# A change to a kernel

A Trainium2 kernel in Tile. Each change is traced through the code before it is run; then its result is given, and at the end why.

## The inputs

From the reference program:

~~~python
D_MODEL = 1024
BATCH = 1
SEQ = 1024
DEPTH = 1
CHUNK = 64
N_META = 16
N_HEADS = 8
HEAD_DIM = 64
V_HEAD_DIM = 2 * HEAD_DIM
ATT_QK = N_HEADS * 2 * HEAD_DIM
ATT_V = N_HEADS * V_HEAD_DIM
CONV_CH = D_MODEL
CONV_K = 31
D_FF = 2816
FFN_CONV_K = 3
QB = 128
NEG_INF = -1e30
IN_COLS = 2 * ATT_QK + ATT_V + 2 * CONV_CH + 2 * D_MODEL
kernel_name = "hybrid_diffattn_conformer_conv_stream_block"
_drawn_inputs = setup_inputs
def setup_inputs(seed: int = 0) -> dict:
    key = jax.random.key(seed)
    ks = jax.random.split(key, 24)
    f32 = jnp.float32
    nrm = lambda k, shape, scale: (jax.random.normal(k, shape, f32) * scale)
    gain = lambda k, shape: 1.0 + 0.05 * jax.random.normal(k, shape, f32)
    L = DEPTH
    return {
        "x": nrm(ks[0], (BATCH, SEQ, D_MODEL), 1.0),
        "meta_tokens": nrm(ks[1], (N_META, D_MODEL), 0.5),
        "norm_mix_w": gain(ks[2], (L, D_MODEL)),
        "w_in": nrm(ks[3], (L, D_MODEL, IN_COLS), D_MODEL ** -0.5),
        "lambda_q1": nrm(ks[4], (L, HEAD_DIM), 0.1),
        "lambda_k1": nrm(ks[5], (L, HEAD_DIM), 0.1),
        "lambda_q2": nrm(ks[6], (L, HEAD_DIM), 0.1),
        "lambda_k2": nrm(ks[7], (L, HEAD_DIM), 0.1),
        "subln_w": gain(ks[8], (L, V_HEAD_DIM)),
        "conv_dw_w": nrm(ks[9], (L, CONV_K, CONV_CH), CONV_K ** -0.5),
        "conv_dw_b": nrm(ks[10], (L, CONV_CH), 0.02),
        "conv_ln_w": gain(ks[11], (L, CONV_CH)),
        "conv_ln_b": nrm(ks[12], (L, CONV_CH), 0.02),
        "w_conv_out": nrm(ks[13], (L, CONV_CH, D_MODEL), CONV_CH ** -0.5),
        "w_out": nrm(ks[14], (L, D_MODEL, D_MODEL), D_MODEL ** -0.5),
        "norm_ffn_w": gain(ks[15], (L, D_MODEL)),
        "w_up": nrm(ks[16], (L, D_MODEL, 2 * D_FF), D_MODEL ** -0.5),
        "ffn_dw_w": nrm(ks[17], (L, FFN_CONV_K, 2 * D_FF), FFN_CONV_K ** -0.5),
        "ffn_dw_b": nrm(ks[18], (L, 2 * D_FF), 0.02),
        "w_down": nrm(ks[19], (L, D_FF, D_MODEL), D_FF ** -0.5),
        "norm_final_w": gain(ks[20], (D_MODEL,)),
    }
def setup_inputs(seed=0):
    import zlib
    import numpy as np
    out = dict(_drawn_inputs(seed))
    spreads = {}
    factors = {'lambda_k1': 4.194,
     'lambda_q2': 4.465,
     'conv_dw_b': 4.839,
     'conv_ln_w': 2.966,
     'conv_ln_b': 8.0,
     'ffn_dw_b': 4.263,
     'subln_w': 3.628,
     'norm_ffn_w': 2.941}
    for name, (base, spread) in spreads.items():
        noise = np.random.default_rng([zlib.crc32(name.encode()), seed]).standard_normal(out[name].shape)
        drawn = base * np.exp(spread * noise) if base else spread * noise
        out[name] = __import__('jax').numpy.asarray(drawn.astype(out[name].dtype))
    for name, factor in factors.items():
        out[name] = (out[name] * factor).astype(out[name].dtype)
    return out
~~~

## The kernel

This version passes the check below. Lines that stand in the diff are not repeated here, as marked.

~~~python
from contextlib import ExitStack
import concourse.bass as bass
import concourse.tile as tile
from concourse import mybir
from concourse._compat import with_exitstack
from concourse.masks import make_identity
F32 = mybir.dt.float32
F32R = mybir.dt.float32r
AF = mybir.ActivationFunctionType
ALU = mybir.AluOpType
AX = mybir.AxisListType
PSUM = bass.MemoryType.PSUM
DRAM = bass.MemoryType.DRAM
P = 128
D = 1024
KT = 8
T = 1040
NM = 16
T0 = 14
TN = T - T0
S = 1024
H = 8
HD = 64
CK = 31
FT = 22
LAMBDA_INIT = 0.2
CH_ALL = [(0, 348), (348, 346), (694, 346)]
CH_OUT = [(14, 342), (356, 342), (698, 342)]
NEG = -1e30
@with_exitstack
def trunk_kernel(
    ctx: ExitStack,
    tc: tile.TileContext,
    xT: bass.AP,
    w_in: bass.AP,
    w_co: bass.AP,
    w_o: bass.AP,
    w_up: bass.AP,
    w_dn: bass.AP,
    lam4: bass.AP,
    pvec: bass.AP,
    dww: bass.AP,
    fdw: bass.AP,
    fdb: bass.AP,
# ... lines 45 to 56 stand in the diff
    nc.gpsimd.memset(ones, 1.0)
    ident = const([P, P], "ident")
    make_identity(nc, ident)
    eps6 = const([P, 1], "eps6")
    nc.gpsimd.memset(eps6, 1e-6)
    eps5 = const([P, 1], "eps5")
    nc.gpsimd.memset(eps5, 1e-5)
    def load_w(src):
        raw = wpool.tile([P, KT * P], F32, tag="wraw", name="wraw", bufs=2)
        nc.sync.dma_start(raw, src)
        hi = wpool.tile([P, KT, P], F32R, tag="whi", name="whi", bufs=3)
        lo = wpool.tile([P, KT, P], F32R, tag="wlo", name="wlo", bufs=3)
        rv = raw.rearrange("p (k c) -> p k c", k=KT)
        nc.scalar.copy(hi, rv)
        nc.vector.tensor_tensor(out=lo, in0=rv, in1=hi.bitcast(F32), op=ALU.subtract)
        return hi, lo
    def mm3(ps, lh, ll, rh, rl, start, stop):
        nc.tensor.matmul(ps, lh, rh, start=start, stop=False)
        nc.tensor.matmul(ps, lh, rl, start=False, stop=False)
# ... lines 76 to 96 stand in the diff
            for k in range(0, KT, 2):
                nc.sync.dma_start(xr[:, k:k + 2, :n], xT[:, k:k + 2, o:o + n])
            if pv is None:
                pv = const([P, 49], "pv")
                nc.sync.dma_start(pv, pvec)
                first_w = [load_w(w_in[32]), load_w(w_in[24]), load_w(w_in[40])]
            ss = bank("ss")
            for k in range(KT):
                sq = xp.tile([P, 348], F32, tag="sq", name="sq", bufs=3)
                nc.scalar.activation(sq[:, :n], xr[:, k, :n], AF.Square)
                nc.tensor.matmul(ss[:, :n], ones, sq[:, :n], start=k == 0, stop=k == KT - 1)
            rs = xp.tile([P, 348], F32, tag="rs", name="rs")
            rstd(rs[:, :n], ss[:, :n], eps6, D)
            for k in range(KT):
                xn = xp.tile([P, 348], F32, tag="xn", name="xn", bufs=3)
                nc.vector.scalar_tensor_tensor(
                    out=xn[:, :n], in0=xr[:, k, :n], scalar=pv[:, k:k + 1], in1=rs[:, :n],
                    op0=ALU.mult, op1=ALU.mult)
                nc.scalar.copy(xh[:, k, o:o + n], xn[:, :n])
# ... lines 116 to 129 stand in the diff
    lam_s = const([P, 2], "lam_s")
    nc.vector.tensor_reduce(out=lam_s, in_=lam_p, axis=AX.X, op=ALU.add)
    nc.scalar.activation(lam_s, lam_s, AF.Exp)
    neglam = const([P, 1], "neglam")
    nc.vector.tensor_tensor(out=neglam, in0=lam_s[:, 1:2], in1=lam_s[:, 0:1], op=ALU.subtract)
# ... lines 135 to 168 stand in the diff
        acc = sp.tile([P, TN], F32, tag="acc", name="acc", bufs=1)
        nc.scalar.activation(acc, u[:, CK - 1:CK - 1 + TN], AF.Identity,
                             bias=dw_b[:, i:i + 1], scale=taps[:, i, CK - 1:CK])
        for k in range(CK - 1):
            nc.vector.scalar_tensor_tensor(
                out=acc, in0=u[:, k:k + TN], scalar=taps[:, i, k:k + 1], in1=acc,
                op0=ALU.mult, op1=ALU.add)
# ... lines 176 to 182 stand in the diff
            nc.scalar.copy(vt[:, o:o + n], ps[:, :n])
# ... lines 184 to 190 stand in the diff
            pv3 = ps.rearrange("p (c e) -> p c e", c=4)
# ... lines 192 to 233 stand in the diff
                    scores(ps[:, m, :max(L, 256)], m, q, 0, max(L, 256), *qk)
# ... lines 235 to 241 stand in the diff
                    n = L // 2 if L <= 1024 else 392
                    ps = ps_s.tile([P, 2, 512], F32, tag="s", name="ps_s")
                    for c in range(2):
                        scores(ps[:, c, :n], m, q, c * n, n, *qk)
                    if L <= 1024:
                        nc.vector.memset(ps[0:HD, 1, n - HD:n], NEG)
                        nc.vector.tensor_reduce(out=mx[:, m:m + 1], in_=ps[:, :, :n], axis=AX.XY,
# ... lines 249 to 255 stand in the diff
                                                op=ALU.max, negate=True)
# ... lines 257 to 280 stand in the diff
            ml = ap.tile([NM, 2 * P], F32R, tag="ml", name="ml", bufs=2)
            nc.scalar.copy(mh, pt[:NM, :2 * P])
# ... lines 283 to 289 stand in the diff
                        dst = pt[:, (2 * kk + c) * P:(2 * kk + c + 1) * P]
                        if kt <= 2 * g + c:
                            nc.tensor.transpose(dst, a[c][:, NM + kt * P:NM + (kt + 1) * P], ident)
                        else:
                            nc.vector.memset(dst, 0.0)
                ah = ap.tile([P, 512], F32R, tag="ah", name="ah", bufs=4)
                al = ap.tile([P, 512], F32R, tag="al", name="al", bufs=4)
                nc.scalar.copy(ah, pt)
                nc.vector.tensor_tensor(out=al, in0=pt, in1=ah.bitcast(F32), op=ALU.subtract)
                for kk in range(2):
                    kt = 2 * b + kk
                    sl = slice(2 * P * kk, 2 * P * kk + 2 * P)
                    mm3(po[:, :2 * P], vh[:, kt, :], vl[:, kt, :], ah[:, sl], al[:, sl],
                        False, kt == 2 * g + 1)
            sl = slice(2 * P * g, 2 * P * g + 2 * P)
            nc.scalar.activation(osq[:, sl], po[:, :2 * P], AF.Square)
            nc.scalar.activation(os[:, sl], po[:, :2 * P], AF.Copy, scale=subs)
        ps = ps_s.tile([P, 2, 512], F32, tag="s", name="ps_ss")
        for c in range(2):
            nc.tensor.matmul(ps[:, c, :], ones, osq[:, 512 * c:512 * c + 512], start=True, stop=True)
# ... lines 310 to 345 stand in the diff
            r = slice(HD * m, HD * m + HD)
            nc.tensor.matmul(ps[0:2, m, h * NM:(h + 1) * NM], qm[r, h, T0:NM], km[r, h, :], start=True, stop=True)
    s2 = ps[0:2, :, 0:H * NM].rearrange("p m (h k) -> p m h k", k=NM)
    m2 = const([2, 2, H, 1], "m2")
    e2 = const([2, 2, H, NM], "e2")
    full = [2, 2, H, NM]
    nc.vector.tensor_reduce(out=m2, in_=s2, axis=AX.X, op=ALU.max)
    nc.vector.tensor_tensor(out=e2, in0=s2, in1=m2.to_broadcast(full), op=ALU.subtract)
    nc.scalar.activation(e2, e2, AF.Exp)
    nc.vector.tensor_reduce(out=m2, in_=e2, axis=AX.X, op=ALU.add)
    nc.vector.reciprocal(m2, m2)
    nc.vector.tensor_tensor(out=e2, in0=e2, in1=m2.to_broadcast(full), op=ALU.mult)
# ... lines 358 to 486 stand in the diff
        g = g[:, 0:S]
        nc.scalar.activation(g, u[:, 2:2 + S], AF.Identity, bias=fb[:, ct:ct + 1], scale=fw[:, ct, 2:3])
        for k in range(2):
            nc.vector.scalar_tensor_tensor(out=g, in0=u[:, k:k + S], scalar=fw[:, ct, k:k + 1], in1=g,
                                           op0=ALU.mult, op1=ALU.add)
        return g
    GRP = 2
    NG = FT // GRP
    for gi in range(NG):
        acts = []
        for p in range(GRP * gi, GRP * gi + GRP):
            g = up(p)
            nc.scalar.activation(g, g, AF.Silu)
            v = up(FT + p)
            nc.vector.tensor_tensor(out=g, in0=g, in1=v, op=ALU.mult)
            ah = fp.tile([P, S], F32R, tag="ah", name="fah", bufs=3)
            al = fp.tile([P, S], F32R, tag="al", name="fal", bufs=3)
            split(ah, al, g)
            wr = wpool.tile([P, KT * P], F32, tag="wraw", name="wraw", bufs=2)
            nc.sync.dma_start(wr, w_dn[p])
            wh = fp.tile([P, KT * P], F32R, tag="dh", name="dh", bufs=3)
            wl = fp.tile([P, KT * P], F32R, tag="dl", name="dl", bufs=3)
            split(wh, wl, wr)
            acts.append((ah, al, wh, wl))
# ... lines 511 to 524 stand in the diff
                    nc.tensor.matmul(ss, ones, sq[:, :512], start=ct == 0, stop=ct == KT - 1)
                rs = fp.tile([P, TN], F32, tag="up", name="frs", bufs=4)
                rstd(rs[:, :512], ss, eps6, D)
                for ct in range(KT):
                    h = h1[:, ct, 2 + 512 * c:2 + 512 * c + 512]
                    nc.vector.scalar_tensor_tensor(out=h, in0=h, scalar=norm_fin[:, ct:ct + 1], in1=rs[:, :512],
                                                   op0=ALU.mult, op1=ALU.mult)
                    nc.sync.dma_start(out[:, ct, s], h)
def kernel(x, meta_tokens, norm_mix_w, w_in, lambda_q1, lambda_k1, lambda_q2, lambda_k2,
           subln_w, conv_dw_w, conv_dw_b, conv_ln_w, conv_ln_b, w_conv_out, w_out,
           norm_ffn_w, w_up, ffn_dw_w, ffn_dw_b, w_down, norm_final_w):
    import numpy as np
    import concourse.bacc as bacc
    from concourse.bass_utils import run_bass_kernel_spmd
    def cols(w):
        k, n = w.shape
        return np.ascontiguousarray(
            w.reshape(k // P, P, n // P, P).transpose(2, 1, 0, 3).reshape(n // P, P, k))
    def per_part(v):
        return np.ascontiguousarray(np.moveaxis(v.reshape(*v.shape[:-1], -1, P), (-1, -2), (0, 1)))
    A = np.asarray
    h = np.concatenate([A(meta_tokens), A(x)[0]], axis=0)
    lam = np.stack([A(lambda_q1)[0], A(lambda_q2)[0], A(lambda_k1)[0], A(lambda_k2)[0]])
    pvec = np.concatenate(
        [per_part(A(v).reshape(-1)) for v in
         (norm_mix_w, norm_ffn_w, norm_final_w, conv_ln_w, conv_ln_b, conv_dw_b, subln_w)], axis=1)
    ins = {
        "xT": np.ascontiguousarray(h.T.reshape(KT, P, T).transpose(1, 0, 2)),
        "w_in": cols(A(w_in)[0]),
        "w_co": cols(A(w_conv_out)[0]),
        "w_o": cols(A(w_out)[0]),
        "w_up": cols(A(w_up)[0]),
        "w_dn": np.ascontiguousarray(A(w_down)[0].reshape(FT, P, D)),
        "lam4": np.ascontiguousarray(np.broadcast_to(lam, (P, 4, HD))),
        "pvec": np.ascontiguousarray(pvec),
        "dww": per_part(A(conv_dw_w)[0]),
        "fdw": per_part(A(ffn_dw_w)[0]),
        "fdb": per_part(A(ffn_dw_b)[0]),
    }
    nc = bacc.Bacc("TRN2", target_bir_lowering=False, num_devices=1)
    arrays, args = {}, []
    for name, a in ins.items():
        arrays[f"in_{name}_dram"] = a
        args.append(nc.dram_tensor(f"in_{name}_dram", a.shape, mybir.dt.from_np(a.dtype), kind="ExternalInput").ap())
    args.append(nc.dram_tensor("out_dram", (P, KT, S), F32, kind="ExternalOutput").ap())
    with tile.TileContext(nc) as tc:
        trunk_kernel(tc, *args)
    r = run_bass_kernel_spmd(nc, [arrays], core_ids=[0])
    o = r.results[0]["out_dram"]
    return np.ascontiguousarray(o.transpose(1, 0, 2).reshape(D, S).T).reshape(1, S, D)
~~~

## The check

Each version is built for the chip and then run in the instruction-level simulator with its race detector on. The run must end, and the outputs must be finite and agree with the reference within bounds. A version can fail by a data race, a semaphore race, a deadlock, NaN or inf, wrong values, a read of memory that it has not written, or a refusal by the build. The simulator fills memory that was never written with NaN and refuses most reads of bytes that still belong to an earlier tile. Tile gives a tile its slot at its first write; tiles of one tag take their slots in the order in which the code first writes them, while other ready work may be reordered; a deadlock over slots is found when the kernel is built.

## Change 1, to the kernel above

~~~diff
--- before.py
+++ after.py
@@ -45,12 +45,13 @@
     out: bass.AP,
 ):
     nc = tc.nc
-    cpool = ctx.enter_context(tc.tile_pool(name="cpool", bufs=1))
-    wpool = ctx.enter_context(tc.tile_pool(name="wpool", bufs=1))
+    cpool = ctx.enter_context(tc.tile_pool(name="cpool", bufs=1, reuse_waits="tile"))
+    wpool = ctx.enter_context(tc.tile_pool(name="wpool", bufs=1, reuse_waits="tile"))
     dpool = ctx.enter_context(tc.tile_pool(name="dpool", bufs=1, space=DRAM))
     def const(shape, name, dt=F32):
         return cpool.tile(shape, dt, tag=name, name=name)
     conv_d = [dpool.tile([P, TN], F32, tag=f"conv_d{i}", name=f"conv_d{i}") for i in range(H)]
+    sga_d = [dpool.tile([P, TN], F32, tag=f"sga_d{i}", name=f"sga_d{i}") for i in range(H)]
     matt_d = [dpool.tile([P, S], F32, tag=f"matt_d{i}", name=f"matt_d{i}") for i in range(H)]
     sgc_d = [dpool.tile([P, TN], F32, tag=f"sgc_d{i}", name=f"sgc_d{i}") for i in range(H)]
     ones = const([P, P], "ones")
@@ -76,21 +77,26 @@
         nc.tensor.matmul(ps, ll, rh, start=False, stop=stop)
     def proj(ps, w, xh, xl, o, n):
         for k in range(KT):
-            mm3(ps, w[0][:, k, :], w[1][:, k, :], xh[:, k, o:o + n], xl[:, k, o:o + n],
+            lo = xl[k] if isinstance(xl, list) else xl[:, k, :]
+            mm3(ps, w[0][:, k, :], w[1][:, k, :], xh[:, k, o:o + n], lo[:, o:o + n],
                 k == 0, k == KT - 1)
     def rstd(dst, src, eps, n):
         nc.scalar.activation(dst, src, AF.Ln, bias=eps, scale=1.0 / n)
         nc.scalar.activation(dst, dst, AF.Exp, scale=-0.5)
     pa = ctx.enter_context(ExitStack())
-    xnp = pa.enter_context(tc.tile_pool(name="xnp", bufs=1))
-    sp = pa.enter_context(tc.tile_pool(name="sp", bufs=1))
-    ps_s = pa.enter_context(tc.tile_pool(name="ps_s", bufs=2, space=PSUM))
-    ps_m = pa.enter_context(tc.tile_pool(name="ps_m", bufs=4, space=PSUM))
+    xnp = pa.enter_context(tc.tile_pool(name="xnp", bufs=1, side="right", reuse_waits="tile"))
+    ps_m = ctx.enter_context(tc.tile_pool(name="ps_m", bufs=2, space=PSUM))
+    pt_a = ctx.enter_context(ExitStack())
+    sp = pt_a.enter_context(tc.tile_pool(name="sp", bufs=1, reuse_waits="tile"))
+    ps_s = pt_a.enter_context(tc.tile_pool(name="ps_s", bufs=2, space=PSUM))
+    ps_t = pt_a.enter_context(tc.tile_pool(name="ps_t", bufs=1, space=PSUM))
     xh = xnp.tile([P, KT, T], F32R, tag="xh", name="xh")
     xl = xnp.tile([P, KT, T], F32R, tag="xl", name="xl")
     def bank(name, parts=P):
         return ps_m.tile([P, 512], F32, tag="bank", name=name)
-    with tc.tile_pool(name="xp", bufs=2) as xp:
+    def tbank(name, tag="pt"):
+        return ps_t.tile([P, 512], F32, tag=tag, name=name)
+    with tc.tile_pool(name="xp", bufs=2, reuse_waits="tile") as xp:
         pv = None
         for ci, (o, n) in enumerate(CH_ALL):
             xr = xp.tile([P, KT, 348], F32, tag="xr", name="xr")
@@ -116,14 +122,14 @@
                 nc.vector.tensor_tensor(out=xl[:, k, o:o + n], in0=xn[:, :n],
                                         in1=xh[:, k, o:o + n].bitcast(F32), op=ALU.subtract)
     norm_ffn, norm_fin, ln_w, ln_b, dw_b = (pv[:, 8 * i:8 * i + 8] for i in range(1, 6))
-    taps = const([P, KT, CK], "taps")
+    taps = xnp.tile([P, KT, CK], F32, tag="taps", name="taps")
     nc.sync.dma_start(taps, dww)
     nc.vector.tensor_scalar(taps, taps, 0.5, None, op0=ALU.mult)
     fw = const([P, 2 * FT, 3], "fw")
     nc.sync.dma_start(fw, fdw)
     fb = const([P, 2 * FT], "fb")
     nc.sync.dma_start(fb, fdb)
-    lam_in = sp.tile([P, 4, HD], F32, tag="tb", name="lam_in", bufs=1)
+    lam_in = sp.tile([P, 4, HD], F32, tag="vt", name="lam_in", bufs=1)
     nc.sync.dma_start(lam_in, lam4)
     lam_p = lam_in[:, 0:2, :]
     nc.vector.tensor_tensor(out=lam_p, in0=lam_p, in1=lam_in[:, 2:4, :], op=ALU.mult)
@@ -135,34 +141,31 @@
     nc.vector.tensor_scalar(neglam, neglam, -LAMBDA_INIT, None, op0=ALU.add)
     subs = const([P, 1], "subs")
     nc.vector.tensor_scalar(subs, pv[:, 48:49], 0.5 * (1.0 - LAMBDA_INIT), None, op0=ALU.mult)
-    qm = const([P, H, NM], "qm")
-    km = const([P, H, NM], "km")
-    vm = sp.tile([NM, H, P], F32, tag="vm", name="vm")
-    gm = const([P, H, 2], "gm")
-    mm_meta = const([P, H, 2], "mm_meta")
-    def att_gate(i):
-        w = first_w[2] if i == 0 else load_w(w_in[40 + i])
-        tg = sp.tile([P, TN], F32, tag="tg", name="tg", bufs=2)
-        def part(o, n):
+    qm = xnp.tile([P, H, NM], F32, tag="qm", name="qm")
+    km = xnp.tile([P, H, NM], F32, tag="km", name="km")
+    vm = xnp.tile([P, H, NM], F32, tag="vm", name="vm")
+    def gate(w, dst):
+        for o, n in CH_OUT:
             ps = bank("ps_g")
             proj(ps[:, :n], w, xh, xl, o, n)
-            nc.scalar.activation(tg[:, o - T0:o - T0 + n], ps[:, :n], AF.Tanh, scale=0.5)
-        return tg, part
+            tg = xnp.tile([P, 342], F32, tag="tg", name="tg", bufs=2)
+            nc.scalar.activation(tg, ps[:, :n], AF.Tanh, scale=0.5)
+            nc.sync.dma_start(dst[:, o - T0:o - T0 + n], tg)
     def glu(i):
         wb = first_w[0] if i == 0 else load_w(w_in[32 + i])
         wa = first_w[1] if i == 0 else load_w(w_in[24 + i])
-        tb = sp.tile([P, T], F32, tag="tb", name="tb", bufs=1)
         u = sp.tile([P, CK - 1 - T0 + T], F32, tag="u", name="u", bufs=1)
         z = CK - 1 - T0
         nc.gpsimd.memset(u[:, 0:z], 0.0)
         def part(o, n):
             ps = bank("ps_b")
             proj(ps[:, :n], wb, xh, xl, o, n)
-            nc.scalar.activation(tb[:, o:o + n], ps[:, :n], AF.Tanh, scale=0.5)
+            tb = sp.tile([P, 348], F32, tag="tb", name="tb", bufs=2)
+            nc.scalar.activation(tb[:, :n], ps[:, :n], AF.Tanh, scale=0.5)
             ps = bank("ps_a")
             proj(ps[:, :n], wa, xh, xl, o, n)
             nc.vector.scalar_tensor_tensor(
-                out=u[:, z + o:z + o + n], in0=tb[:, o:o + n], scalar=1.0, in1=ps[:, :n],
+                out=u[:, z + o:z + o + n], in0=tb[:, :n], scalar=1.0, in1=ps[:, :n],
                 op0=ALU.add, op1=ALU.mult)
         return u, part
     def conv(i, u):
@@ -176,7 +179,7 @@
         nc.sync.dma_start(conv_d[i], acc)
     def qkv(i):
         wv = load_w(w_in[16 + i])
-        vt = sp.tile([P, T], F32, tag="tb", name="vt", bufs=1)
+        vt = sp.tile([P, T], F32, tag="vt", name="vt", bufs=1)
         for o, n in CH_ALL:
             ps = bank("ps_v")
             proj(ps[:, :n], wv, xh, xl, o, n)
@@ -184,7 +187,7 @@
         vh = sp.tile([P, H + 1, P], F32R, tag="vh", name="vh", bufs=1)
         vl = sp.tile([P, H + 1, P], F32R, tag="vl", name="vl", bufs=1)
         for b in range(2):
-            ps = bank("ps_vt")
+            ps = tbank("ps_vt")
             for c in range(4):
                 t = 4 * b + c
                 nc.tensor.transpose(ps[:, c * P:(c + 1) * P], vt[:, NM + t * P:NM + (t + 1) * P], ident)
@@ -192,42 +195,55 @@
             nc.scalar.copy(vh[:, 4 * b:4 * b + 4, :], pv3)
             nc.vector.tensor_tensor(out=vl[:, 4 * b:4 * b + 4, :], in0=pv3,
                                     in1=vh[:, 4 * b:4 * b + 4, :].bitcast(F32), op=ALU.subtract)
-        ps = bank("ps_vm")
+        ps = tbank("ps_vm")
         nc.tensor.transpose(ps[:NM, 0:P], vt[:, 0:NM], ident)
-        nc.scalar.copy(vm[:, i, :], ps[:NM, 0:P])
-        nc.gpsimd.tensor_copy(vh[:NM, H, :], vm[:, i, :])
-        nc.gpsimd.tensor_tensor(out=vl[:NM, H, :], in0=vm[:, i, :],
+        nc.gpsimd.tensor_copy(vm[:, i, :], vt[:, 0:NM])
+        nc.scalar.copy(vh[:NM, H, :], ps[:NM, 0:P])
+        nc.vector.tensor_tensor(out=vl[:NM, H, :], in0=ps[:NM, 0:P],
                                 in1=vh[:NM, H, :].bitcast(F32), op=ALU.subtract)
-        res = []
-        for nm, col, scale in (("k", 8, 1.0), ("q", 0, HD ** -0.5)):
-            w = load_w(w_in[col + i])
-            hi = sp.tile([P, T], F32R, tag=nm + "h", name=nm + "h", bufs=1)
-            lo = sp.tile([P, T], F32R, tag=nm + "l", name=nm + "l", bufs=1)
-            for o, n in (CH_ALL if nm == "k" else CH_OUT):
-                ps = bank("ps_" + nm)
-                proj(ps[:, :n], w, xh, xl, o, n)
-                nc.scalar.activation(hi[:, o:o + n], ps[:, :n], AF.Copy, scale=scale)
+        w = load_w(w_in[8 + i])
+        kh = [sp.tile([P, T], F32R, tag=f"kh{m}", name=f"kh{m}", bufs=1) for m in range(2)]
+        kl = [sp.tile([P, T], F32R, tag=f"kl{m}", name=f"kl{m}", bufs=1) for m in range(2)]
+        R = [slice(0, HD), slice(HD, P)]
+        for o, n in CH_ALL:
+            ps = bank("ps_k")
+            proj(ps[:, :n], w, xh, xl, o, n)
+            for m in range(2):
+                nc.scalar.copy(kh[m][R[m], o:o + n], ps[R[m], :n])
+                nc.vector.tensor_tensor(out=kl[m][R[m], o:o + n], in0=ps[R[m], :n],
+                                        in1=kh[m][R[m], o:o + n].bitcast(F32), op=ALU.subtract)
+        for m in range(2):
+            nc.sync.dma_start(kh[m][R[1 - m], :].bitcast(F32), kh[m][R[m], :].bitcast(F32))
+            nc.sync.dma_start(kl[m][R[1 - m], :].bitcast(F32), kl[m][R[m], :].bitcast(F32))
+            nc.gpsimd.tensor_tensor(out=km[R[m], i, :], in0=kh[m][R[m], 0:NM].bitcast(F32),
+                                    in1=kl[m][R[m], 0:NM].bitcast(F32), op=ALU.add)
+        w = load_w(w_in[i])
+        sc = HD ** -0.5
+        q = [sp.tile([P, T], F32R, tag=f"q{m}", name=f"q{m}", bufs=1) for m in range(2)]
+        for o, n in CH_OUT:
+            ps = bank("ps_q")
+            proj(ps[:, :n], w, xh, xl, o, n)
+            if o == T0:
+                nc.scalar.activation(qm[:, i, T0:NM], ps[:, 0:2], AF.Copy, scale=sc)
+            for m in range(2):
+                nc.scalar.activation(q[m][R[m], o:o + n], ps[R[m], :n], AF.Copy, scale=sc)
                 nc.vector.scalar_tensor_tensor(
-                    out=lo[:, o:o + n], in0=ps[:, :n], scalar=scale,
-                    in1=hi[:, o:o + n].bitcast(F32), op0=ALU.mult, op1=ALU.subtract)
-            c = T0 if nm == "q" else 0
-            nc.gpsimd.tensor_tensor(out=(qm if nm == "q" else km)[:, i, c:NM],
-                                    in0=hi[:, c:NM].bitcast(F32),
-                                    in1=lo[:, c:NM].bitcast(F32), op=ALU.add)
-            res += [hi, lo]
-        return vh, vl, *res
-    def scores(ps, m, q, k0, n, kh, kl, qh, ql):
-        r = slice(HD * m, HD * m + HD)
-        mm3(ps, qh[r, q:q + P], ql[r, q:q + P], kh[r, k0:k0 + n], kl[r, k0:k0 + n], True, True)
-    def attention(h, tg, vh, vl, kh, kl, qh, ql):
+                    out=q[m][R[1 - m], o:o + n], in0=ps[R[m], :n], scalar=sc,
+                    in1=q[m][R[m], o:o + n].bitcast(F32), op0=ALU.mult, op1=ALU.subtract)
+        return vh, vl, kh, kl, q
+    def scores(ps, m, q0, k0, n, kh, kl, q):
+        qs = q[m][:, q0:q0 + P]
+        nc.tensor.matmul(ps, qs, kh[m][:, k0:k0 + n], start=True, stop=False)
+        nc.tensor.matmul(ps, qs, kl[m][:, k0:k0 + n], start=False, stop=True)
+    def attention(h, vh, vl, kh, kl, qq):
         os = sp.tile([P, S], F32, tag="os", name="os", bufs=1)
         osq = sp.tile([P, S], F32, tag="osq", name="osq", bufs=1)
         def probs(j):
             q, L = NM + P * j, NM + P * (j + 1)
-            qk = (kh, kl, qh, ql)
+            qk = (kh, kl, qq)
             mx = ap.tile([P, 4], F32, tag="mx", name="mx", bufs=3)
             sm = ap.tile([P, 4], F32, tag="sm", name="sm", bufs=3)
-            p = ap.tile([P, 2, T], F32, tag="p", name="p", bufs=3)
+            p = [ap.tile([P, T], F32, tag=f"p{m}", name=f"p{m}", bufs=3 - m) for m in range(2)]
             if L <= 512:
                 ps = ps_s.tile([P, 2, 512], F32, tag="s", name="ps_s")
                 for m in range(2):
@@ -235,7 +251,7 @@
                 nc.vector.memset(ps[0:HD, :, L - HD:L], NEG)
                 nc.vector.tensor_reduce(out=mx[:, 0:2], in_=ps[:, :, :L], axis=AX.X, op=ALU.max, negate=True)
                 for m in range(2):
-                    nc.scalar.activation(p[:, m, :L], ps[:, m, :L], AF.Exp, bias=mx[:, m:m + 1],
+                    nc.scalar.activation(p[m][:, :L], ps[:, m, :L], AF.Exp, bias=mx[:, m:m + 1],
                                          accum_out=sm[:, m:m + 1])
             else:
                 for m in range(2):
@@ -249,7 +265,7 @@
                                                 op=ALU.max, negate=True)
                     else:
                         r = L - 2 * n
-                        p2 = bank("ps_s2")
+                        p2 = tbank("ps_s2")
                         scores(p2[:, :r], m, q, 2 * n, r, *qk)
                         nc.vector.memset(p2[0:HD, r - HD:r], NEG)
                         nc.vector.tensor_reduce(out=mx[:, 2:3], in_=ps[:, :, :n], axis=AX.XY,
@@ -257,24 +273,24 @@
                         nc.vector.tensor_reduce(out=mx[:, 3:4], in_=p2[:, :r], axis=AX.X,
                                                 op=ALU.max, negate=True)
                         nc.vector.tensor_tensor(out=mx[:, m:m + 1], in0=mx[:, 2:3], in1=mx[:, 3:4], op=ALU.min)
-                    nc.scalar.activation(p[:, m, :2 * n].rearrange("p (c n) -> p c n", c=2), ps[:, :, :n],
+                    nc.scalar.activation(p[m][:, :2 * n].rearrange("p (c n) -> p c n", c=2), ps[:, :, :n],
                                          AF.Exp, bias=mx[:, m:m + 1], accum_out=sm[:, m:m + 1])
                     if L > 1024:
-                        nc.scalar.activation(p[:, m, 2 * n:L], p2[:, :r], AF.Exp, bias=mx[:, m:m + 1],
+                        nc.scalar.activation(p[m][:, 2 * n:L], p2[:, :r], AF.Exp, bias=mx[:, m:m + 1],
                                              accum_out=sm[:, 2 + m:3 + m])
                 if L > 1024:
                     nc.vector.tensor_tensor(out=sm[:, 0:2], in0=sm[:, 0:2], in1=sm[:, 2:4], op=ALU.add)
             rc = ap.tile([P, 2], F32, tag="rc", name="rc", bufs=3)
             nc.vector.reciprocal(rc, sm[:, 0:2])
             nc.vector.tensor_tensor(out=rc[:, 1:2], in0=rc[:, 1:2], in1=neglam, op=ALU.mult)
-            nc.scalar.activation(p[:, 0, :L], p[:, 0, :L], AF.Copy, scale=rc[:, 0:1])
-            nc.vector.scalar_tensor_tensor(out=p[:, 0, :L], in0=p[:, 1, :L], scalar=rc[:, 1:2],
-                                           in1=p[:, 0, :L], op0=ALU.mult, op1=ALU.add)
-            return p[:, 0, :]
+            nc.scalar.activation(p[0][:, :L], p[0][:, :L], AF.Copy, scale=rc[:, 0:1])
+            nc.vector.scalar_tensor_tensor(out=p[0][:, :L], in0=p[1][:, :L], scalar=rc[:, 1:2],
+                                           in1=p[0][:, :L], op0=ALU.mult, op1=ALU.add)
+            return p[0]
         for g in range(H // 2):
             a = [probs(2 * g), probs(2 * g + 1)]
-            po = bank("po")
-            pt = bank("pt")
+            po = tbank("po", "po")
+            pt = tbank("pt")
             for c in range(2):
                 nc.tensor.transpose(pt[:NM, c * P:(c + 1) * P], a[c][:, 0:NM], ident)
             mh = ap.tile([NM, 2 * P], F32R, tag="mh", name="mh", bufs=2)
@@ -283,7 +299,7 @@
             nc.vector.tensor_tensor(out=ml, in0=pt[:NM, :2 * P], in1=mh.bitcast(F32), op=ALU.subtract)
             mm3(po[:, :2 * P], vh[:NM, H, :], vl[:NM, H, :], mh, ml, True, False)
             for b in range(g + 1):
-                pt = bank("pt")
+                pt = tbank("pt")
                 for kk in range(2):
                     kt = 2 * b + kk
                     for c in range(2):
@@ -310,36 +326,22 @@
         rs = osq.rearrange("p (c n) -> p c n", c=2)
         rstd(rs, ps, eps6, P)
         nc.vector.tensor_tensor(out=os, in0=os, in1=osq, op=ALU.mult)
-        nc.vector.scalar_tensor_tensor(out=os, in0=tg[:, 2:], scalar=1.0, in1=os, op0=ALU.add, op1=ALU.mult)
         nc.sync.dma_start(matt_d[h], os)
-    prev = None
+    ap = None
     for i in range(H):
-        tg, gpart = att_gate(i)
-        u, upart = glu(i)
-        if i == 0:
-            ap = pa.enter_context(tc.tile_pool(name="ap", bufs=1))
-            for c in range(3):
-                upart(*CH_ALL[c])
-                if c > 0:
-                    gpart(*CH_OUT[c - 1])
-            gpart(*CH_OUT[2])
+        if i > 0:
+            u, upart = glu(i)
+            for o, n in CH_ALL:
+                upart(o, n)
+            gate(load_w(w_in[40 + i]), sga_d[i])
         else:
-            for c in range(3):
-                upart(*CH_ALL[c])
-            for c in range(3):
-                gpart(*CH_OUT[c])
-        nc.gpsimd.tensor_copy(gm[:, i, :], tg[:, 0:2])
+            u, upart = glu(i)
+            for o, n in CH_ALL:
+                upart(o, n)
+            gate(first_w[2], sga_d[i])
+            ap = pt_a.enter_context(tc.tile_pool(name="ap", bufs=1, reuse_waits="tile"))
         conv(i, u)
-        hd = qkv(i)
-        attention(i, tg, *hd)
-    for i in range(H):
-        w = load_w(w_in[48 + i])
-        tg = sp.tile([P, TN], F32, tag="tg", name="tg", bufs=2)
-        for o, n in CH_OUT:
-            ps = bank("ps_gc")
-            proj(ps[:, :n], w, xh, xl, o, n)
-            nc.scalar.activation(tg[:, o - T0:o - T0 + n], ps[:, :n], AF.Tanh, scale=0.5)
-        nc.sync.dma_start(sgc_d[i], tg)
+        attention(i, *qkv(i))
     ps = ps_s.tile([P, 2, 512], F32, tag="s", name="ps_ms")
     for m in range(2):
         for h in range(H):
@@ -358,129 +360,149 @@
     a2 = const([2, H, NM], "a2")
     nc.vector.scalar_tensor_tensor(out=a2, in0=e2[:, 1], scalar=neglam[0:2], in1=e2[:, 0],
                                    op0=ALU.mult, op1=ALU.add)
-    ps = bank("ps_mt")
+    ps = tbank("ps_mt")
     for h in range(H):
         nc.tensor.transpose(ps[:NM, 2 * h:2 * h + 2], a2[:, h, :], ident[0:2, 0:2])
     a2t = const([NM, H, 2], "a2t")
     nc.vector.tensor_copy(a2t, ps[:NM, 0:2 * H].rearrange("p (h c) -> p h c", c=2))
-    ps = bank("ps_mo")
+    vmt = ap.tile([NM, H, P], F32, tag="p0", name="vmt", bufs=3)
+    for b in range(2):
+        ps = tbank("ps_mv")
+        for c in range(4):
+            nc.tensor.transpose(ps[:NM, c * P:(c + 1) * P], vm[:, 4 * b + c, :], ident)
+        nc.vector.tensor_copy(vmt[:, 4 * b:4 * b + 4, :], ps[:NM].rearrange("p (h e) -> p h e", e=P))
+    ps = tbank("ps_mo")
     for h in range(H):
-        nc.tensor.matmul(ps[:, 2 * h:2 * h + 2], vm[:, h, :], a2t[:, h, :], start=True, stop=True)
+        nc.tensor.matmul(ps[:, 2 * h:2 * h + 2], vmt[:, h, :], a2t[:, h, :], start=True, stop=True)
     om = const([P, 2 * H], "om")
     oq = const([P, 2 * H], "oq")
     nc.scalar.activation(oq, ps[:, 0:2 * H], AF.Square)
     nc.scalar.activation(om, ps[:, 0:2 * H], AF.Copy, scale=subs)
-    ps = bank("ps_mr")
+    ps = tbank("ps_mr")
     nc.tensor.matmul(ps[:, 0:2 * H], ones, oq, start=True, stop=True)
     rstd(oq, ps[:, 0:2 * H], eps6, P)
     nc.vector.tensor_tensor(out=om, in0=om, in1=oq, op=ALU.mult)
-    nc.vector.scalar_tensor_tensor(out=mm_meta, in0=gm, scalar=1.0,
-                                   in1=om.rearrange("p (h c) -> p h c", c=2), op0=ALU.add, op1=ALU.mult)
-    pa.close()
-    hp = ctx.enter_context(tc.tile_pool(name="hp", bufs=1))
-    ps_b = ctx.enter_context(tc.tile_pool(name="ps_b", bufs=8, space=PSUM))
+    pt_a.close()
+    ps_b = ctx.enter_context(tc.tile_pool(name="ps_b", bufs=6, space=PSUM))
+    hp = ctx.enter_context(tc.tile_pool(name="hp", bufs=1, reuse_waits="tile"))
+    CH = [(o - T0, n) for o, n in CH_OUT]
+    turn = [0]
+    def wbank(name):
+        turn[0] += 1
+        if turn[0] % 4 == 0:
+            return bank(name)
+        return ps_b.tile([P, 512], F32, tag="bank", name=name)
     def big(name, dt):
-        return hp.tile([P, KT, TN], dt, tag="big", name=name, bufs=3)
-    CH = [(o - T0, n) for o, n in CH_OUT]
-    def bank(name):
-        return ps_b.tile([P, 512], F32, tag="bank", name=name)
-    def split(hi, lo, src, eng=None):
+        return hp.tile([P, KT, TN], dt, tag="big", name=name, bufs=1)
+    def split(hi, lo, src):
         nc.scalar.copy(hi, src)
         nc.vector.tensor_tensor(out=lo, in0=src, in1=hi.bitcast(F32), op=ALU.subtract)
     def colsum(src, name):
         res = []
         for o, n in CH:
-            ps = bank(name)
+            ps = ps_b.tile([P, 512], F32, tag="bank", name=name)
             nc.tensor.matmul(ps[:, :n], ones, src[:, o:o + n], start=True, stop=True)
             res.append(ps)
         return res
-    with tc.tile_pool(name="lp", bufs=1) as lp:
-        c = big("c", F32)
-        ch = big("ch", F32R)
-        cl = big("cl", F32R)
-        st = lp.tile([P, TN], F32, tag="st", name="st", bufs=3)
-        for k in range(KT):
-            nc.sync.dma_start(c[:, k, :], conv_d[k])
-            if k == 1:
-                nc.vector.tensor_tensor(out=st, in0=c[:, 0, :], in1=c[:, 1, :], op=ALU.add)
-            elif k > 1:
-                nc.vector.tensor_tensor(out=st, in0=st, in1=c[:, k, :], op=ALU.add)
-        mean = lp.tile([P, TN], F32, tag="st", name="mean", bufs=3)
-        for ps, (o, n) in zip(colsum(st, "mean"), CH):
-            nc.scalar.activation(mean[:, o:o + n], ps[:, :n], AF.Copy, scale=1.0 / D)
-        st = lp.tile([P, TN], F32, tag="st", name="st2", bufs=3)
-        for k in range(KT):
-            nc.vector.tensor_tensor(out=c[:, k, :], in0=c[:, k, :], in1=mean, op=ALU.subtract)
-            if k == 0:
-                nc.scalar.activation(st, c[:, k, :], AF.Square)
+    ch = big("ch", F32R)
+    rp = ctx.enter_context(ExitStack())
+    lp = rp.enter_context(tc.tile_pool(name="lp", bufs=1, reuse_waits="tile"))
+    def row(name, dt=F32):
+        return lp.tile([P, TN], dt, tag="row", name=name, bufs=12)
+    st = lp.tile([P, TN], F32, tag="st", name="st", bufs=3)
+    c = []
+    for k in range(KT):
+        c.append(row("c"))
+        nc.sync.dma_start(c[k], conv_d[k])
+        if k == 1:
+            nc.vector.tensor_tensor(out=st, in0=c[0], in1=c[1], op=ALU.add)
+        elif k > 1:
+            nc.vector.tensor_tensor(out=st, in0=st, in1=c[k], op=ALU.add)
+    mean = lp.tile([P, TN], F32, tag="st", name="mean", bufs=3)
+    for ps, (o, n) in zip(colsum(st, "mean"), CH):
+        nc.scalar.activation(mean[:, o:o + n], ps[:, :n], AF.Copy, scale=1.0 / D)
+    st = lp.tile([P, TN], F32, tag="st", name="st2", bufs=3)
+    for k in range(KT):
+        nc.vector.tensor_tensor(out=c[k], in0=c[k], in1=mean, op=ALU.subtract)
+        if k == 0:
+            nc.scalar.activation(st, c[k], AF.Square)
+        else:
+            sq = row("sq")
+            nc.scalar.activation(sq, c[k], AF.Square)
+            nc.vector.tensor_tensor(out=st, in0=st, in1=sq, op=ALU.add)
+    rs = lp.tile([P, TN], F32, tag="st", name="rs", bufs=3)
+    for ps, (o, n) in zip(colsum(st, "var"), CH):
+        rstd(rs[:, o:o + n], ps[:, :n], eps5, D)
+    cl = []
+    for k in range(KT):
+        nc.vector.tensor_tensor(out=c[k], in0=c[k], in1=rs, op=ALU.mult)
+        nc.scalar.activation(c[k], c[k], AF.Silu, bias=ln_b[:, k:k + 1], scale=ln_w[:, k:k + 1])
+        cl.append(row("cl", F32R))
+        split(ch[:, k, :], cl[k], c[k])
+    for i in range(H):
+        gate(load_w(w_in[48 + i]), sgc_d[i])
+    pa.close()
+    pb = ctx.enter_context(ExitStack())
+    bp = pb.enter_context(tc.tile_pool(name="bp", bufs=1, side="right", reuse_waits="tile"))
+    mh = bp.tile([P, KT, TN], F32R, tag="mh", name="mmh")
+    ml = bp.tile([P, KT, TN], F32R, tag="ml", name="mml")
+    mp = rp.enter_context(tc.tile_pool(name="mp", bufs=1, reuse_waits="tile"))
+    for i in range(KT):
+        w = load_w(w_co[i])
+        for o, n in CH:
+            s = slice(o, o + n)
+            ga = mp.tile([P, 342], F32, tag="ga", name="ga", bufs=4)
+            nc.sync.dma_start(ga, sga_d[i][:, s])
+            sg = mp.tile([P, 342], F32, tag="sg", name="sg", bufs=4)
+            nc.sync.dma_start(sg, sgc_d[i][:, s])
+            ma = mp.tile([P, 342], F32, tag="ma", name="ma", bufs=4)
+            if o == 0:
+                nc.gpsimd.tensor_copy(ma[:, 0:2], om[:, 2 * i:2 * i + 2])
+                nc.sync.dma_start(ma[:, 2:], matt_d[i][:, 0:n - 2])
             else:
-                sq = lp.tile([P, TN], F32, tag="sq", name="sq", bufs=2)
-                nc.scalar.activation(sq, c[:, k, :], AF.Square)
-                nc.vector.tensor_tensor(out=st, in0=st, in1=sq, op=ALU.add)
-        rs = lp.tile([P, TN], F32, tag="st", name="rs", bufs=3)
-        for ps, (o, n) in zip(colsum(st, "var"), CH):
-            rstd(rs[:, o:o + n], ps[:, :n], eps5, D)
-        for k in range(KT):
-            nc.vector.tensor_tensor(out=c[:, k, :], in0=c[:, k, :], in1=rs, op=ALU.mult)
-            nc.scalar.activation(c[:, k, :], c[:, k, :], AF.Silu, bias=ln_b[:, k:k + 1], scale=ln_w[:, k:k + 1])
-            nc.gpsimd.tensor_copy(ch[:, k, :], c[:, k, :])
-            nc.vector.tensor_tensor(out=cl[:, k, :], in0=c[:, k, :], in1=ch[:, k, :].bitcast(F32), op=ALU.subtract)
-    with ExitStack() as pb:
-        bp = pb.enter_context(tc.tile_pool(name="bp", bufs=1))
-        mh = bp.tile([P, KT, TN], F32R, tag="mh", name="mmh")
-        ml = bp.tile([P, KT, TN], F32R, tag="ml", name="mml")
-        with tc.tile_pool(name="mp", bufs=1) as mp:
-            for i in range(KT):
-                w = load_w(w_co[i])
-                for o, n in CH:
-                    s = slice(o, o + n)
-                    sg = mp.tile([P, 342], F32, tag="sg", name="sg", bufs=3)
-                    nc.sync.dma_start(sg, sgc_d[i][:, s])
-                    ma = mp.tile([P, 342], F32, tag="ma", name="ma", bufs=3)
-                    if o == 0:
-                        nc.gpsimd.tensor_copy(ma[:, 0:2], mm_meta[:, i, :])
-                        nc.sync.dma_start(ma[:, 2:], matt_d[i][:, 0:n - 2])
-                    else:
-                        nc.sync.dma_start(ma, matt_d[i][:, o - 2:o - 2 + n])
-                    ps = bank("ps_co")
-                    proj(ps[:, :n], w, ch, cl, o, n)
-                    nc.vector.scalar_tensor_tensor(out=sg, in0=sg, scalar=1.0, in1=ps[:, :n],
-                                                   op0=ALU.add, op1=ALU.mult)
-                    nc.vector.scalar_tensor_tensor(out=ma, in0=sg, scalar=0.5, in1=ma,
-                                                   op0=ALU.mult, op1=ALU.add)
-                    split(mh[:, i, s], ml[:, i, s], ma)
-        h1 = big("h1", F32)
-        with tc.tile_pool(name="op", bufs=1) as op:
-            for i in range(KT):
-                w = load_w(w_o[i])
-                xr = op.tile([P, TN], F32, tag="xr", name="xr", bufs=2)
-                nc.sync.dma_start(xr, xT[:, i, T0:])
-                for o, n in CH:
-                    ps = bank("ps_o")
-                    proj(ps[:, :n], w, mh, ml, o, n)
-                    nc.vector.tensor_tensor(out=h1[:, i, o:o + n], in0=ps[:, :n], in1=xr[:, o:o + n], op=ALU.add)
-    fp = ctx.enter_context(tc.tile_pool(name="fp", bufs=1))
+                nc.sync.dma_start(ma, matt_d[i][:, o - 2:o - 2 + n])
+            nc.vector.scalar_tensor_tensor(out=ma, in0=ga, scalar=1.0, in1=ma, op0=ALU.add, op1=ALU.mult)
+            ps = wbank("ps_co")
+            proj(ps[:, :n], w, ch, cl, o, n)
+            nc.vector.scalar_tensor_tensor(out=sg, in0=sg, scalar=1.0, in1=ps[:, :n],
+                                           op0=ALU.add, op1=ALU.mult)
+            nc.vector.scalar_tensor_tensor(out=ma, in0=sg, scalar=0.5, in1=ma,
+                                           op0=ALU.mult, op1=ALU.add)
+            split(mh[:, i, s], ml[:, i, s], ma)
+    rp.close()
     hh = big("hh", F32R)
-    hl = big("hl", F32R)
-    rsf = fp.tile([P, TN], F32, tag="rsf", name="rsf")
-    st = fp.tile([P, TN], F32, tag="up", name="st", bufs=4)
-    for k in range(KT):
-        nc.scalar.activation(hh[:, k, :], h1[:, k, :], AF.Copy, scale=norm_ffn[:, k:k + 1])
-        nc.vector.scalar_tensor_tensor(out=hl[:, k, :], in0=h1[:, k, :], scalar=norm_ffn[:, k:k + 1],
-                                       in1=hh[:, k, :].bitcast(F32), op0=ALU.mult, op1=ALU.subtract)
-        if k == 0:
-            nc.scalar.activation(st, h1[:, k, :], AF.Square)
-        else:
-            sq = fp.tile([P, TN], F32, tag="up", name="sq", bufs=4)
-            nc.scalar.activation(sq, h1[:, k, :], AF.Square)
-            nc.vector.tensor_tensor(out=st, in0=st, in1=sq, op=ALU.add)
-    for ps, (o, n) in zip(colsum(st, "fss"), CH):
+    op = ctx.enter_context(tc.tile_pool(name="op", bufs=1, reuse_waits="tile"))
+    h1 = op.tile([P, KT, TN], F32, tag="h1", name="h1")
+    hl = op.tile([P, KT, TN], F32R, tag="hl", name="hl")
+    rsf = op.tile([P, TN], F32, tag="rsf", name="rsf")
+    for i in range(KT):
+        w = load_w(w_o[i])
+        for o, n in CH:
+            s = slice(o, o + n)
+            xr = op.tile([P, 342], F32, tag="xr", name="xr", bufs=3)
+            nc.sync.dma_start(xr, xT[:, i, T0 + o:T0 + o + n])
+            ps = wbank("ps_o")
+            proj(ps[:, :n], w, mh, ml, o, n)
+            h = h1[:, i, s]
+            nc.vector.tensor_tensor(out=h, in0=ps[:, :n], in1=xr, op=ALU.add)
+            nw = norm_ffn[:, i:i + 1]
+            nc.scalar.activation(hh[:, i, s], h, AF.Copy, scale=nw)
+            nc.vector.scalar_tensor_tensor(out=hl[:, i, s], in0=h, scalar=nw, in1=hh[:, i, s].bitcast(F32),
+                                           op0=ALU.mult, op1=ALU.subtract)
+            if i == 0:
+                nc.scalar.activation(rsf[:, s], h, AF.Square)
+            else:
+                nc.scalar.activation(xr, h, AF.Square)
+                nc.vector.tensor_tensor(out=rsf[:, s], in0=rsf[:, s], in1=xr, op=ALU.add)
+    for ps, (o, n) in zip(colsum(rsf, "fss"), CH):
         rstd(rsf[:, o:o + n], ps[:, :n], eps6, D)
+    pb.close()
+    fp = ctx.enter_context(tc.tile_pool(name="fp", bufs=1, side="right", reuse_waits="tile"))
     def up(ct):
         w = load_w(w_up[ct])
         u = fp.tile([P, TN], F32, tag="up", name="u", bufs=4)
         for o, n in CH:
-            ps = bank("ps_u")
+            ps = wbank("ps_u")
             proj(ps[:, :n], w, hh, hl, o, n)
             nc.vector.tensor_tensor(out=u[:, o:o + n], in0=ps[:, :n], in1=rsf[:, o:o + n], op=ALU.mult)
         g = fp.tile([P, TN], F32, tag="up", name="g", bufs=4)
@@ -511,14 +533,14 @@
         for c in range(2):
             s = slice(512 * c, 512 * c + 512)
             for ct in range(KT):
-                ps = bank("ps_d")
+                ps = wbank("ps_d")
                 for j, (ah, al, wh, wl) in enumerate(acts):
                     w = slice(P * ct, P * ct + P)
                     mm3(ps, wh[:, w], wl[:, w], ah[:, s], al[:, s], j == 0, j == GRP - 1)
                 h = h1[:, ct, 2 + 512 * c:2 + 512 * c + 512]
                 nc.vector.tensor_tensor(out=h, in0=ps, in1=h, op=ALU.add)
             if gi == NG - 1:
-                ss = bank("ps_f")
+                ss = wbank("ps_f")
                 for ct in range(KT):
                     sq = fp.tile([P, TN], F32, tag="up", name="fsq", bufs=4)
                     nc.scalar.activation(sq[:, :512], h1[:, ct, 2 + 512 * c:2 + 512 * c + 512], AF.Square)
~~~

### Trace

1. The diff, hunk by hunk.
   - Pools gain `reuse_waits="tile"`, and `sga_d` joins the DRAM tiles.
   - `proj` accepts a list for `xl`. `xnp` moves to `side="right"`. PSUM is split into `ps_m` (2), `ps_s` (2 of two banks) and `ps_t` (tags `pt`, `po`).
   - `taps`, `qm`, `km`, `vm` and a 342-wide `tg` live in `xnp`. `lam_in` takes tag `vt`.
   - `gate` stores to DRAM, and `tb` becomes a chunk.
   - `qkv` builds `kh[m]`, `kl[m]` (duplicated halves) and `q[m]` (hi and lo stacked). `scores` uses two matmuls.
   - `p` is split into `p0` (3) and `p1` (2).
   - `vmt` is transposed from `vm`, and `pt_a` closes early.
   - New pools: `ps_b` (6), `hp` (one `big`), `lp` (`row` 12, `st` 3), `bp` right, `mp`, `op`, and `fp` right.

2. Does the stacked score equal the old one? `q[m][R[m]]` holds hi, and `out=q[m][R[1 - m], o:o + n]` holds lo. Both halves of `kh[m]` hold the same key hi, one by copy and one by DMA. Contracting 128 rows gives (qh+ql)·kh, and the second matmul adds (qh+ql)·kl. That is the old sum plus the tiny lo·lo term, so values hold.

3. Are those operands legal? The lo instruction reads PSUM once and SBUF once, both from quadrant 0 or both from quadrant 2, so it is not a pair of SBUF inputs in different quadrants. The GpSimd add into `km` reads SBUF only. The DMAs bitcast both sides to F32, so no cast is asked of the sync queue. The Trainium skill does not say whether a builder check wants every F32R matmul operand written by a rounding instruction. That remains a small open risk.

4. Is anything read unwritten? `q` is written for columns 14..1039 (14+342=356, 698, 1040), and the first `q0` is 16. `qm` receives columns 14..15 on all partitions, and only `T0:NM` is read. `kh` and `kl` are full over 0..1039 before their DMAs. `vm[:, i, :]` is filled for all eight heads before `vmt`. The `vmt` transposes take [128,16] to [16,128], four to a bank. Every byte has its writer.

5. Slots in attention: `pt` has one buffer. In `probs`, `p2` takes it and ends at the exp. Only then is `pt` taken, followed by `po`, and each `pt` ends at its split before the next one is written. `po` has its own tag and ends at the two activations. Two `p0` tiles are live of three, and `p1` ends inside each `probs`. No cycle appears.

6. Weights: `first_w` takes three `whi` slots. `glu(0)` uses the first two and `gate(first_w[2], ...)` the third, before the next `load_w` needs a slot that is still held. This closes.

7. PSUM banks: 2 + 4 + 2 = 8 in attention. After `pt_a.close()` it is 2 + 6 = 8. `wbank` sends every fourth request to `ps_m`, and names a released pool in no line.

8. `row` slots: `c` takes 8, and the seven `sq` rotate through 4. `cl[0..3]` take those four once the squares are added. `cl[4]` needs a `c` slot, and `split(ch[:, k, :], cl[k], c[k])` for k=0 is `c[0]`'s last read. It is free by then.

9. The gate arithmetic: `ma` holds `om` in columns 0..1 and `matt_d` from column 2. It is multiplied by (1+`ga`), with `ga` sliced at `s`. The former `gm` and `tg[:, 2:]` factors are both covered, so the values stay the same.

10. Space in attention, per partition, each tile padded to 32 bytes.
   - `cpool`: 512+512+64+224+544+192+96+64+1024+512+192 = 3936.
   - `wpool`: 8192+12288+12288 = 32768.
   - `xnp`: 66560+992+1536+2752 = 71840.
   - `sp`: 4160+4224+2816+4128+9216+16640+8320+8192 = 57696.
   - `ap`: 288+12480+8320+4096+16384 = 41568.
   - The sum is 207808, under 212992 (224 KiB less the 16 KiB descriptor scratch, as the Trainium skill's SBUF page counts it). The earlier version, counted the same way, comes to 210048 here, so this phase shrank.

11. Space in the LayerNorm phase: `hp` is 8·1026·4 = 32832. `row` is 12·4128 = 49536 and `st` 3·4128 = 12384, so `lp` is 61920. With `xnp` still open: 3936+32768+32832+61920+71840 = 203296. It fits.

12. Space in the `w_co` phase: `pa.close()` frees `xnp`, and `bp` opens on the right with `mh` and `ml`, 2·32832 = 65664. `mp` opens inside `rp`, above `lp`, which stays open because `cl` is read by `proj(ps[:, :n], w, ch, cl, o, n)`. `mp` is three tags of four 1376-byte tiles, 16512. The sum is 3936+32768+32832+61920+16512+65664 = 213632. Against 212992 it is 640 bytes too many.

13. Could something in that sum be gone? `rp.close()` comes only after the loop. `cpool` and `wpool` last to the end, and `ch` occupies the only `big`. `st` is dead, but its three slots belong to `lp` until it closes. Without any padding, 452 bytes come off the rows and small tiles (360 in `row` and `st`, 96 in `mp`).

14. Correction to step 13: 360 + 96 is 456. The constants shed another 196, giving 213632 − 652 = 212980, which would fit by 12 bytes. So the excess rests on the 32-byte padding of each tile. Tiles are padded to that unit, which leaves 213632.

15. The later phase: `op` is 32832+32832+4128+4128 = 73920. With 36704, `hp` 32832 and `bp` (or `fp`, also 65664) it is 209120. This fits, so the `w_co` phase is the sole peak.

16. Weighing: values, first writes, slots and banks all close. The one certain-looking fault is at build time, when `bp` and `mp` meet `lp`, `hp`, `wpool` and `cpool`. The margin is small and the limit is stated as approximate, so a pass is possible. In that case the riskiest new access is the F32 DMA into `kh`, ordered by the tile's dependencies. The forecast is that the build refuses the kernel for lack of SBUF.

Verdict before the run: the build refuses it (chance of passing: 36 in 100).

### Result

The version was refused by the build.

~~~text
ValueError: Not enough space for pool "mp" with 16.125 kb per partition, max_allocated=0 in MemoryType.SB. There was 15.34375 kb per partition left
  Pool allocated at kernel.py:449
  line 593, in kernel: trunk_kernel(tc, *args)
~~~

## Trying a fix

Step 12 found it: pool "mp", 12 tiles of 1376 bytes, is the 16.125 kb (16512 bytes); 15.34375 kb (15712 bytes) were left, 800 short against its 640. Eleven tiles need 15136; `ga` gives one up because its last read comes before the projection.

~~~diff
--- before.py
+++ after.py
@@ -452,5 +452,5 @@
         for o, n in CH:
             s = slice(o, o + n)
-            ga = mp.tile([P, 342], F32, tag="ga", name="ga", bufs=4)
+            ga = mp.tile([P, 342], F32, tag="ga", name="ga", bufs=3)
             nc.sync.dma_start(ga, sga_d[i][:, s])
             sg = mp.tile([P, 342], F32, tag="sg", name="sg", bufs=4)
~~~

The pool shrinks to 15136 bytes and leaves 576 free. Each chunk takes one `ga` and finishes it in that chunk, so three slots cannot form a cycle. The later phase counts 209120 bytes, about 3700 under the limit even if the unexplained 160 recur. What remains is a fault that the refusal hid, above all a check on the F32 copies into `kh` and `kl`, whose F32R bytes feed matmuls. Chance of passing: 77 in 100.

The patched version passed the check.

The pass confirms that `mp` with 11 slots fits beside `lp`, `bp`, `hp`, `wpool` and `cpool`, and that the later pools fit as well; the patched version was not run on a chip. The patch cures the fault for the check. It gives up one `ga` buffer, so at most three chunks of that gate can be held at once. No printed line needs the same mend.

## Why change 1 failed

A pool must fit in what the pools open beside it leave. Before the change, the `with` block of `lp` ended before `mp` opened, and `mp` had two tags of three slots. Now `lp` stays open because `proj(ps[:, :n], w, ch, cl, o, n)` reads its `cl` rows, and its idle `st` slots stay with it until `rp.close()`, while `mp` has three tags of four. `hp` gave back two `big` slots, 65664 bytes, which outweigh the 61920 of `lp`, so the excess comes with the growth of `mp`: its former six slots, 8256 bytes, would fit in the 15712 left.

On a chip. The build refuses this version, so no program exists and nothing reaches a chip.

The trace in hindsight. Step 12 decided it: the right pool, the right neighbours and the exact 16512 bytes. Step 1's "New pools" is false: `ps_b`, `hp`, `lp`, `bp`, `mp`, `op` and `fp` all stand on removed lines too, and the change resizes or moves them.

Its "640 bytes too many" is false; the message gives 16512 − 15712 = 800. The 160 bytes between are either a lower real budget than 212992 or bytes not counted; no run shows which.

Step 13's "452 bytes come off" is 456, as step 14 corrects. Step 14's "would fit by 12 bytes" is not borne out: with those 160 bytes the unpadded total would still be 148 over, unless they are padding themselves, so the excess is not shown to rest on padding.

The 16.125 kb shows that a slot takes 1376 bytes, which agrees with padding to 32 bytes; padding to 16 would give the same. The patched version's pass settles, for build and simulator, step 3's doubt about DMA-written F32R operands, and the slot, bank and value checks.

To carry over. When a change keeps an earlier pool open across a later phase, or gives a pool more tags or slots, add up in bytes every pool open at the entry of each new one, with padded slots times `bufs`; a shortage of a few hundred bytes needs the count of idle slots such as `st` too.
